# A change to a kernel

A Trainium2 kernel in Tile. Each change is traced through the code before it is run; then its result is given, and at the end why.

## The inputs

From the reference program:

~~~python
D_MODEL = 1024
BATCH = 1
SEQ = 128
DEPTH = 1
DEC_BATCH = 1
DEC_SEQ = 1024
PAST_LEN = 128
GRID_W = 64
N_ATT_HEADS = 8
DIFF_HEAD_DIM = 64
V_HEAD_DIM = 2 * DIFF_HEAD_DIM
QK_WIDTH = N_ATT_HEADS * 2 * DIFF_HEAD_DIM
D_ATT = N_ATT_HEADS * V_HEAD_DIM
D_LRU = 1024
N_LRU_BLOCKS = 8
LRU_BLOCK = D_LRU // N_LRU_BLOCKS
CONV_WIDTH = 4
LRU_C = 8.0
D_MIX = D_ATT + D_LRU
SPLITS = (QK_WIDTH, 2 * QK_WIDTH, 2 * QK_WIDTH + D_ATT, 2 * QK_WIDTH + 2 * D_ATT, 2 * QK_WIDTH + 2 * D_ATT + D_LRU)
D_IN_TOTAL = 2 * QK_WIDTH + 2 * D_ATT + 2 * D_LRU
ROPE_BASE = 10000.0
Q_BLOCK = 128
EPS = 1e-6
kernel_name = "hybrid_diffattn_rglru_prefix_step"
_drawn_inputs = setup_inputs
def setup_inputs(seed: int = 0) -> dict:
    key = jax.random.key(seed)
    ks = jax.random.split(key, 32)
    f32 = jnp.float32
    nrm = lambda k, s, sc: jax.random.normal(k, s, f32) * sc
    a0 = jax.random.uniform(ks[20], (DEPTH, 2, D_LRU), f32, 0.9, 0.999)
    s0 = a0 ** (1.0 / LRU_C)
    return {
        "x_prompt": nrm(ks[0], (BATCH, SEQ, D_MODEL), 1.0),
        "x_sample": nrm(ks[1], (DEC_BATCH, DEC_SEQ, D_MODEL), 1.0),
        "cache_k": nrm(ks[2], (DEC_BATCH, DEPTH, PAST_LEN, N_ATT_HEADS, 2 * DIFF_HEAD_DIM), 1.0),
        "cache_v": nrm(ks[3], (DEC_BATCH, DEPTH, PAST_LEN, N_ATT_HEADS, V_HEAD_DIM), 1.0),
        "state_lru": nrm(ks[4], (DEC_BATCH, DEPTH, 2, D_LRU), 0.5),
        "c": nrm(ks[5], (DEC_BATCH, D_MODEL), 1.0),
        "c_ctx": nrm(ks[6], (D_MODEL,), 1.0),
        "w_ada": nrm(ks[7], (DEPTH, D_MODEL, 3 * D_MODEL), 0.5 * D_MODEL ** -0.5),
        "b_ada": nrm(ks[8], (DEPTH, 3 * D_MODEL), 0.02),
        "g_pre": 1.0 + nrm(ks[9], (DEPTH, D_MODEL), 0.02),
        "w_in": nrm(ks[10], (DEPTH, D_MODEL, D_IN_TOTAL), D_MODEL ** -0.5),
        "lambda_q1": nrm(ks[11], (DEPTH, DIFF_HEAD_DIM), 0.1),
        "lambda_k1": nrm(ks[12], (DEPTH, DIFF_HEAD_DIM), 0.1),
        "lambda_q2": nrm(ks[13], (DEPTH, DIFF_HEAD_DIM), 0.1),
        "lambda_k2": nrm(ks[14], (DEPTH, DIFF_HEAD_DIM), 0.1),
        "g_subln": 1.0 + nrm(ks[15], (DEPTH, V_HEAD_DIM), 0.02),
        "conv_w": nrm(ks[16], (DEPTH, CONV_WIDTH, D_LRU), CONV_WIDTH ** -0.5),
        "conv_b": nrm(ks[17], (DEPTH, D_LRU), 0.02),
        "w_rgate": nrm(ks[18], (DEPTH, 2, N_LRU_BLOCKS, LRU_BLOCK, LRU_BLOCK), LRU_BLOCK ** -0.5),
        "b_rgate": nrm(ks[19], (DEPTH, 2, D_LRU), 0.02),
        "w_igate": nrm(ks[21], (DEPTH, 2, N_LRU_BLOCKS, LRU_BLOCK, LRU_BLOCK), LRU_BLOCK ** -0.5),
        "b_igate": nrm(ks[22], (DEPTH, 2, D_LRU), 0.02),
        "lru_lambda": jnp.log(s0) - jnp.log1p(-s0),
        "w_out": nrm(ks[23], (DEPTH, D_MIX, D_MODEL), D_MIX ** -0.5),
        "g_post": 1.0 + nrm(ks[24], (DEPTH, D_MODEL), 0.02),
    }
def setup_inputs(seed=0):
    import zlib
    import numpy as np
    out = dict(_drawn_inputs(seed))
    spreads = {}
    factors = {'cache_k': 8.0,
     'cache_v': 8.0,
     'state_lru': 3.653,
     'g_pre': 2.991,
     'lambda_q1': 3.533,
     'lambda_k1': 8.0,
     'lambda_q2': 8.0,
     'lambda_k2': 8.0,
     'g_subln': 26.343,
     'b_rgate': 8.0,
     'b_igate': 7.495,
     'g_post': 22.65}
    for name, (base, spread) in spreads.items():
        noise = np.random.default_rng([zlib.crc32(name.encode()), seed]).standard_normal(out[name].shape)
        drawn = base * np.exp(spread * noise) if base else spread * noise
        out[name] = __import__('jax').numpy.asarray(drawn.astype(out[name].dtype))
    for name, factor in factors.items():
        out[name] = (out[name] * factor).astype(out[name].dtype)
    return out
~~~

## The kernel

This version passes the check below. Parts that the changes do not touch are left out, as marked.

~~~python
from contextlib import ExitStack
import numpy as np
import concourse.bass as bass
import concourse.tile as tile
from concourse import mybir
from concourse._compat import with_exitstack
from concourse.masks import make_identity
F32 = mybir.dt.float32
F32R = mybir.dt.float32r
F16 = mybir.dt.float16
I32 = mybir.dt.int32
AF = mybir.ActivationFunctionType
ALU = mybir.AluOpType
AX = mybir.AxisListType
PSUM = bass.MemoryType.PSUM
DRAM = bass.MemoryType.DRAM
P = 128
D = 1024
KT = D // P
NH = 8
HD = 64
CTX = 128
LAT = 1024
T = CTX + LAT
CH = 384
NCH = T // CH
KEYS = CTX + LAT
NT = T // P
UW = 1158
# ... lines 30 to 32 left out
SC = 32.0
LAM_INIT = 0.2
GRID_W = 64
GROUPS = [(8, 9, 10, 11), (12, 13, 14, 15), (0, 1, 2, 3), (4, 5)]
AMONG = (1, 2, 3, 4, 5, 6)
# ... lines 38 to 44 stand in the diff
def wt(n):
    return {4: 1.3}.get(n % 9, 1.0)
def _granules():
    out = dict(BEGIN)
    for count, a, b in SPANS:
        done, phase = 0, 0
        for n in range(a, b + 1):
            left = count - done
            want = count * sum(wt(i) for i in range(a, n + 1)) / sum(wt(i) for i in range(a, b + 1)) - done
            first = 1 if phase == 3 else 0
            if n % 9 == 4 and n > 4:
                first = (4 - phase) % 4
                second = 3 if want > first + 1.5 else 0
            elif phase == 0:
                second = 3
            elif phase == 3:
# ... lines 61 to 64 left out
            if n == NTILES - 1:
                first, second = first + second, 0
# ... lines 67 to 77 left out
VEC_OFF = {}
# ... lines 79 to 84 left out
def hybrid_step_kernel(ctx: ExitStack, tc: tile.TileContext, io):
    nc = tc.nc
    V, S, G, PE = nc.vector, nc.scalar, nc.gpsimd, nc.tensor
    const = ctx.enter_context(tc.tile_pool(name="const", bufs=1))
    dr = ctx.enter_context(tc.tile_pool(name="dr", bufs=1, space=DRAM))
    def f(ap):
        return ap.bitcast(F32)
    def move(out, in_):
# ... lines 93 to 98 stand in the diff
        PE.matmul(out, lhsT=ll, rhs=rh, start=False, stop=stop)
    qs = [dr.tile([P, NT, 4, P], F16, name=f"qs{h}") for h in range(NH)]
    ks = dr.tile([P, NH, 2, T + CTX], F16, name="ks")
    vs = [dr.tile([P, 2, 2, 10, P], F16, name=f"vs{i}") for i in range(NH // 2)]
    sgs = [dr.tile([P, T], F32, name=f"sgs{h}") for h in range(NH)]
    mixg = [dr.tile([P, NT, len(g), 2, P] if i < 2 else [P, len(g), 2, T], F32R, name=f"mix{i}")
            for i, g in enumerate(GROUPS)]
    mix = {kt: mixg[i][:, :, j] if i < 2 else mixg[i][:, j] for i, g in enumerate(GROUPS) for j, kt in enumerate(g)}
    gate_d = dr.tile([2, D], F32, name="gate_d")
    ctx.enter_context(tc.manual_schedule())
    vec = const.tile([P, NVEC], F32, name="vec")
    nc.sync.dma_start(out=vec, in_=io["vecs"])
# ... lines 111 to 113 left out
    ident = const.tile([P, P], F32, name="ident")
    onesf = const.tile([P, P], F32, name="onesf")
    epsc = const.tile([P, 1], F32, name="epsc")
    G.memset(onesf, 1.0)
    G.memset(epsc, EPS)
    make_identity(nc, ident)
    epsh = const.tile([P, NH], F32, name="epsh")
    lam = const.tile([P, 1], F32, name="lam")
# ... lines 122 to 127 stand in the diff
    stout = const.tile([P, 16], F32, name="stout")
    sc1 = const.tile([P, 2, KT], F32, name="sc1")
    sh1 = const.tile([P, 2, KT], F32, name="sh1")
    cs = const.tile([P, KT, 2], F32, name="cs")
    picks = const.tile([P, 2, 2], F32, name="picks")
    pick = const.tile([P, 2, 2], F32R, name="pick")
    G.memset(picks, 0.0)
    for w in range(2):
        G.memset(picks[:, w, w:w + 1], 1.0)
    V.tensor_copy(out=pick, in_=picks)
    def newton(k, x, y, t):
        yi = y.bitcast(I32)
        if k == 1:
            V.tensor_scalar(out=yi, in0=x.bitcast(I32), scalar1=0x7FFFFFFF, scalar2=1, op0=ALU.bitwise_and,
                            op1=ALU.logical_shift_right)
        elif k == 2:
            V.tensor_scalar(out=yi, in0=yi, scalar1=-1, scalar2=0x5EF759DF, op0=ALU.mult, op1=ALU.add)
        elif k % 3 == 0:
            V.tensor_tensor(out=t, in0=y, in1=y, op=ALU.mult)
        elif k % 3 == 1:
            V.tensor_tensor(out=t, in0=t, in1=x, op=ALU.mult)
# ... lines 149 to 154 stand in the diff
    wo_raws = {}
    def load_wo(kt, half):
        if half and kt in (6, 7):
            if kt == 6:
                wo_raws["last"] = kp.tile([P, 2, 512], F32, tag="vt", name="wor67")
# ... lines 160 to 162 left out
        nc.sync.dma_start(out=wo_raws[kt, half], in_=io["w_out"][kt * P:(kt + 1) * P, half * 512:(half + 1) * 512])
    wos = {}
    def split_wo(kt, half, eng=G):
        wh = kp.tile([P, 512], F32R, tag="woh", name=f"woh{kt}_{half}", bufs=8)
        wl = kp.tile([P, 512], F32R, tag="wol", name=f"wol{kt}_{half}", bufs=8)
        S.copy(out=wh, in_=wo_raws[kt, half])
        split_lo(eng, wl, wo_raws[kt, half], wh)
# ... lines 170 to 174 left out
    def load_v(h):
        vts[h] = kp.tile([P, 2, 10, P], F16, tag="vt", name=f"vt{h}")
        nc.sync.dma_start(out=vts[h], in_=vs[h // 2][:, h % 2])
    def load_q(n):
        h, i = tiles[n]
        qts[h, i] = kp.tile([P, 4, P], F16, tag="qt", name=f"qt{h}_{i}", bufs=5)
# ... lines 181 to 185 left out
        move(out=lts[g, t].rearrange("p k s c -> p (k s) c"), in_=src.rearrange("p k s c -> p (k s) c"))
    with ExitStack() as pa:
        psa = pa.enter_context(tc.tile_pool(name="psa", bufs=1, space=PSUM))
        def big(name):
            return psa.tile([P, 3, 512], F32, tag="big", name=name)
# ... lines 191 to 198 stand in the diff
            order.append((20 + n // 2, n % 2))
            if n in AMONG:
                h = AMONG.index(n)
                order.append((12 + h // 2, h % 2))
            if n + 1 < NH:
                order.append((16 + (n + 1) // 2, (n + 1) % 2))
        for pr in range(4):
            order += [(b + pr, m) for b in ((0, 4, 8) if pr else (0, 8, 4)) for m in range(2)]
# ... lines 207 to 233 stand in the diff
        def tick():
# ... lines 235 to 267 stand in the diff
            V.tensor_tensor(out=cs, in0=cs, in1=cond, op=ALU.mult)
            V.tensor_scalar(out=gsub, in0=vcol("g_subln"), scalar1=LAM_INIT - 1.0, scalar2=None, op0=ALU.mult)
            def softplus():
                z, az, ez, s_, s2, pz = (sp.tile([P, 16], F32, name=f"sp{i}") for i in range(6))
                V.tensor_scalar(out=z, in0=vcol("lru_lambda"), scalar1=-1.0, scalar2=None, op0=ALU.mult)
                V.tensor_tensor(out=az, in0=z, in1=vcol("lru_lambda"), op=ALU.min)
                S.activation(out=ez, in_=az, func=AF.Exp)
                V.tensor_scalar(out=s_, in0=ez, scalar1=2.0, scalar2=None, op0=ALU.add)
                V.reciprocal(out=s_, in_=s_)
                V.tensor_tensor(out=s_, in0=s_, in1=ez, op=ALU.mult)
                V.tensor_tensor(out=s2, in0=s_, in1=s_, op=ALU.mult)
                V.memset(pz, 1.0 / 17.0)
                for n in range(15, 0, -2):
                    V.tensor_tensor(out=pz, in0=pz, in1=s2, op=ALU.mult)
                    V.tensor_scalar(out=pz, in0=pz, scalar1=1.0 / n, scalar2=None, op0=ALU.add)
                V.tensor_tensor(out=pz, in0=pz, in1=s_, op=ALU.mult)
                V.tensor_scalar(out=z, in0=z, scalar1=0.0, scalar2=None, op0=ALU.max)
                V.scalar_tensor_tensor(out=z, in0=pz, scalar=2.0, in1=z, op0=ALU.mult, op1=ALU.add)
                V.tensor_scalar(out=spn, in0=z, scalar1=-8.0, scalar2=None, op0=ALU.mult)
                V.tensor_scalar(out=spp, in0=z, scalar1=8.0, scalar2=None, op0=ALU.mult)
            softplus()
# ... lines 289 to 311 stand in the diff
                for i in range(4):
                    PE.transpose(t4[:, i], modr[half, part][:, i * P:(i + 1) * P], ident[0:2, 0:2])
                kk = part * 8 + half * 4
                V.tensor_tensor(out=modT[:, kk:kk + 4], in0=t4,
                                in1=vec[:, ba + kk:ba + kk + 4].unsqueeze(2).to_broadcast([P, 4, 2]), op=ALU.add)
            def scales(half):
                k0 = half * 4
                for w in range(2):
# ... lines 320 to 325 stand in the diff
            def modulate(k, eng=V, hi=S):
                for w, a, b in ((1, 0, CTX), (0, CTX, T)):
                    if eng is V:
                        V.tensor_scalar(out=xt[k][:, a:b], in0=xt[k][:, a:b], scalar1=sc1[:, w, k:k + 1],
                                        scalar2=sh1[:, w, k:k + 1], op0=ALU.mult, op1=ALU.add)
                    else:
                        S.activation(out=xt[k][:, a:b], in_=xt[k][:, a:b], func=AF.Identity, scale=sc1[:, w, k:k + 1],
                                     bias=sh1[:, w, k:k + 1])
                if hi is S:
                    S.copy(out=hTh[k], in_=xt[k])
# ... lines 336 to 410 stand in the diff
            lprod = lamv[:, 0::2, :]
            lsum = const.tile([P, 2], F32, name="lsum")
            nsc = const.tile([P, 1], F32, name="nsc")
            def use():
                V.tensor_tensor(out=lprod, in0=lamv[:, 0::2, :], in1=lamv[:, 1::2, :], op=ALU.mult)
                V.tensor_reduce(out=lsum, in_=lprod, axis=AX.X, op=ALU.add)
                S.activation(out=lsum, in_=lsum, func=AF.Exp)
                V.tensor_tensor(out=lam, in0=lsum[:, 0:1], in1=lsum[:, 1:2], op=ALU.subtract)
                V.tensor_scalar(out=lam, in0=lam, scalar1=LAM_INIT, scalar2=None, op0=ALU.add)
# ... lines 420 to 422 left out
                V.reciprocal(out=nsc, in_=nsc)
# ... lines 424 to 427 left out
        lp = lp_.enter_context(tc.tile_pool(name="lp", bufs=2, reuse_waits="tile"))
        cw0 = VEC_OFF["conv_w"][0]
        cb0 = VEC_OFF["conv_b"][0]
        xp = [lp.tile([P, UW + 3], F32, tag="xp", name=f"xp{i}") for i in range(2)]
        for t_ in xp:
            G.memset(t_[:, 0:1], 0.0)
            G.memset(t_[:, 129:131], 0.0)
# ... lines 435 to 445 stand in the diff
            u = lp.tile([P, UW], F32, tag="u", name=f"u{n}")
            V.tensor_scalar(out=u, in0=x_[:, 0:UW], scalar1=vec[:, cw0 + n:cw0 + n + 1],
                            scalar2=vec[:, cb0 + n:cb0 + n + 1], op0=ALU.mult, op1=ALU.add)
            for j in range(1, 4):
                V.scalar_tensor_tensor(out=u, in0=x_[:, j:j + UW], scalar=vec[:, cw0 + 8 * j + n:cw0 + 8 * j + n + 1],
                                       in1=u, op0=ALU.mult, op1=ALU.add)
            uh = lp.tile([P, UW], F32R, tag="uh", name=f"uh{n}", bufs=1)
            S.copy(out=uh, in_=u)
            blk[n] = {"u": u, "uh": uh}
        def load_gw(n):
            gw = lp.tile([P, 4, P], F32, tag="gw", name=f"gw{n}", bufs=1)
            nc.sync.dma_start(out=gw[:, 0:2], in_=io["w_rgate"][:, n].rearrange("d p c -> p d c"))
            nc.sync.dma_start(out=gw[:, 2:4], in_=io["w_igate"][:, n].rearrange("d p c -> p d c"))
            blk["gw", n] = gw
        def round_gw(n):
            gwh = lp.tile([P, 4, P], F32R, tag="gwh", name=f"gwh{n}", bufs=1)
# ... lines 462 to 471 left out
        def gate(n, d, kind):
# ... lines 473 to 478 left out
            b0 = VEC_OFF["b_igate" if kind else "b_rgate"][0] + 8 * d + n
# ... lines 480 to 504 left out
        def scan(n, d):
# ... lines 506 to 508 left out
            s0 = VEC_OFF["state_lru"][0] + sidx
            step = 1 if d == 0 else -1
            for b0, b1, init in ((0, CTX, 0.0), (ULAT, ULAT + LAT, vec[:, s0:s0 + 1])):
                V.tensor_tensor_scan(out=h_[:, b0:b1][:, ::step], data0=a_[:, b0:b1][:, ::step],
# ... lines 513 to 527 stand in the diff
        def mixed(n):
            sg, hf = blk[n]["sg"], blk[n]["w", 0]
            for a, b, o in ((0, CTX, 0), (CTX, T, ULAT - CTX)):
                V.tensor_tensor(out=sg[:, a:b], in0=sg[:, a:b], in1=hf[:, a + o:b + o], op=ALU.mult)
        def mix_split(n):
            sg = blk[n]["sg"]
            mh = lp.tile([P, T], F32R, tag="a", name=f"lmh{n}")
            ml = lp.tile([P, T], F32R, tag="a", name=f"lml{n}")
            V.tensor_copy(out=mh, in_=sg)
            split_lo(V, ml, sg, mh)
            blk[n]["mix"] = (mh, ml)
# ... lines 539 to 552 stand in the diff
                    blk["q0"] = lp.tile([P, T + CTX], F32, tag="u", name="qfq0")
                qk_chunk(0, 0, blk["q0"], j)
        def qk_chunk(which, h, t_, j):
# ... lines 556 to 563 stand in the diff
        for n in range(NH):
            p = n - 1
            round_gw(n)
            if p >= 0:
# ... lines 568 to 576 left out
                gated(p, 1)
            gaccs = []
            for j in range(NCH):
                acc = small(f"g{n}_{j}")
# ... lines 581 to 595 stand in the diff
            asg = None
            if n in AMONG:
                h = AMONG.index(n)
                haccs = []
                for j in range(NCH):
                    acc = small(f"ga{h}_{j}")
# ... lines 602 to 615 stand in the diff
            gate(n, 0, 0)
            next_chunk(n, 0)
            if p >= 0:
                mixed(p)
# ... lines 620 to 627 left out
        def finish_state():
            nc.sync.dma_start(out=io["o_state"], in_=stout)
# ... lines 630 to 639 left out
        cosT = lp.tile([P, LAT], F32, tag="uh", name="cosT", bufs=1)
# ... lines 641 to 652 left out
        def qk_block(which, h):
            name = f"{'qk'[which]}{h}"
            w_ = T + CTX if which else T
            first = (which, h) == (0, 0)
            t_ = blk["q0"] if first else lp.tile([P, T + CTX], F32, tag="u", name=f"qf{name}")
            unit = qksc[:, which, h:h + 1]
            d = {}
            def squares():
                d["sq"] = lp.tile([P, 1], F32, tag="qsq", name=f"sq{name}")
                junk = lp.tile([P, T + CTX], F32, tag="a", name=f"j{name}")
                S.activation(out=junk[:, :w_], in_=t_[:, :w_], func=AF.Square, accum_out=d["sq"])
            def context_keys():
                tp = small(f"ktp{h}")
                PE.transpose(tp[:, :P], t_[:, :CTX], ident)
                ko = lp.tile([P, P], F32, tag="ko", name=f"ko{h}")
                S.copy(out=ko, in_=tp[:, :P])
                nc.sync.dma_start(out=io["o_k"][:, h * P:(h + 1) * P], in_=ko)
# ... lines 670 to 683 stand in the diff
                rope(t_, name)
            def halves():
                d["hl"] = lp.tile([P, 2, T + CTX], F16, tag="w", name=f"hl{name}")
                hi, lo = (d["hl"][:, x, :w_] for x in range(2))
                S.activation(out=hi, in_=t_[:, :w_], func=AF.Copy, scale=unit)
                V.scalar_tensor_tensor(out=lo, in0=t_[:, :w_], scalar=unit, in1=hi, op0=ALU.mult, op1=ALU.subtract)
            def send():
                for part in range(2):
                    for mp in range(2):
                        half = d["hl"][64 * mp:64 * mp + 64, part]
                        if which:
                            r = 64 * (mp ^ part)
                            nc.sync.dma_start(out=ks[r:r + 64, h, mp], in_=half)
                        else:
                            for r in (slice(0, 64), slice(64, 128)):
                                nc.sync.dma_start(out=qs[h][r, :, 2 * part + mp],
# ... lines 700 to 716 left out
        def v_block(pr):
            vf = [lp.tile([P, 10, P], F32, tag="gs0", name=f"vf{pr}_{m}") for m in range(2)]
            vmx = lp.tile([P, 2, 10], F32, tag="vmx", name=f"vmx{pr}")
            for m in range(2):
                nc.sync.dma_start(out=vf[m][:, 9], in_=io["cache_v"][:, (2 * pr + m) * P:(2 * pr + m + 1) * P])
            def vmax(t):
                for m in range(2):
                    V.tensor_reduce(out=vmx[:, m, t:t + 1], in_=vf[m][:, t], axis=AX.X, op=ALU.max, apply_absolute_value=True)
            hi, lo = wts[place[8 + pr, 0] // 2]
            for t in range(NT):
                acc = small(f"v{pr}_{t}")
                a3 = acc[:, :2 * P].rearrange("p (m c) -> p m c", m=2)
                c = slice(t * P, (t + 1) * P)
# ... lines 730 to 742 stand in the diff
            V.tensor_reduce(out=vm, in_=vmx, axis=AX.X, op=ALU.max)
            vr = lp.tile([2, 1], F32, tag="vr", name=f"vr{pr}")
            vb = lp.tile([2, P], F32, tag="vb", name=f"vb{pr}")
            sgv = lp.tile([P, 2], F32, tag="sgv", name=f"sgv{pr}")
            def peak():
                tp = small(f"vmt{pr}")
                PE.transpose(tp[0:2, :P], vm, ident)
                V.tensor_reduce(out=vr, in_=tp[0:2, :P], axis=AX.X, op=ALU.max)
                V.tensor_scalar(out=vr, in0=vr, scalar1=2.0 ** -100, scalar2=None, op0=ALU.max)
                V.tensor_scalar(out=vr.bitcast(I32), in0=vr.bitcast(I32), scalar1=0x7F800000, scalar2=None,
                                op0=ALU.bitwise_and)
                V.reciprocal(out=vr, in_=vr)
                V.tensor_scalar(out=vb, in0=onesf[0:2], scalar1=vr, scalar2=VSC, op0=ALU.mult, op1=ALU.mult)
            def spread():
                tp = small(f"vmu{pr}")
                PE.transpose(tp[:, 0:2], vb, ident[0:2, 0:2])
# ... lines 759 to 778 left out
        def gate_step(i):
            half, k = divmod(i, KT)
            c = slice(half * 512, (half + 1) * 512)
            if k % 2 == 0:
                grow["raw"] = lp.tile([P, 2, 512], F32, tag="sg", name=f"gwa{i}")
                nc.sync.dma_start(out=grow["raw"], in_=io["w_ada"][k * P:(k + 2) * P, 2 * D + half * 512:2 * D + half * 512 + 512]
                                  .rearrange("(k p) c -> p k c", p=P))
            raw = grow["raw"][:, k % 2]
            def add():
# ... lines 788 to 794 left out
            def split(w):
                s_ = grow["sum"][w]
                both = grow["hl"] = lp.tile([P, 2, 512], F32R, tag="gw", name=f"ghl{half}{w}", bufs=1)
                S.copy(out=both[:, 0], in_=s_)
                split_lo(V, both[:, 1], s_, both[:, 0])
            def total(w):
                if w == 0:
                    grow["acc"] = small(f"gacc{half}")
                acc = grow["acc"]
# ... lines 804 to 806 left out
            def bias():
                acc = grow["acc"]
# ... lines 809 to 820 left out
        for i in range(2 * KT):
            after(20 + 3 * i, (lambda i=i: gate_step(i)))
        for pr in range(NH // 2):
            for m in range(2):
                qk_block(0, 2 * pr + m)
            if pr == 0:
                v_block(pr)
            for m in range(2):
                qk_block(1, 2 * pr + m)
            if pr:
                v_block(pr)
        def g_block(pool, h):
            gaccs = []
            for j in range(NCH):
                acc = small(f"ga{h}_{j}")
# ... lines 836 to 845 stand in the diff
            tick()
        lp_.close()
        kp = ctx.enter_context(tc.tile_pool(name="kp", bufs=2, side="right", reuse_waits="tile"))
        gp_ = pa.enter_context(tc.tile_pool(name="gp", bufs=1, reuse_waits="tile"))
# ... lines 850 to 856 left out
        after(2, lambda: [split_wo(kt, 0, V if kt % 2 else G) for kt in GROUPS[0][:2]])
        after(3, lambda: [split_wo(kt, 0, V if kt % 2 else G) for kt in GROUPS[0][2:]])
# ... lines 859 to 869 left out
    with ExitStack() as pb:
        psb = pb.enter_context(tc.tile_pool(name="psb", bufs=2, space=PSUM, reuse_waits="tile"))
        kb = pb.enter_context(tc.tile_pool(name="kb", bufs=1, reuse_waits="tile"))
# ... lines 873 to 876 left out
        def small(name, tag):
            return psb.tile([P, 512], F32, tag=tag, name=name, bufs=1)
# ... lines 879 to 897 left out
        def out_evac(po, first, t, half, shared=False):
# ... lines 899 to 918 left out
        def scores(n, mp, between=None):
# ... lines 920 to 927 left out
            total = d["sm"] if mp else kqs[h][:, i:i + 1]
# ... lines 929 to 931 left out
            unit = back[:, h:h + 1]
# ... lines 933 to 976 left out
        def pv(n):
# ... lines 978 to 983 left out
            acc = small(f"pv{n}", "pv")
# ... lines 985 to 996 left out
        def gates(h):
            heads[h]["sg"] = kb.tile([P, T], F32, tag="x2", name=f"sga{h}")
# ... lines 999 to 1010 left out
        def scale(h):
# ... lines 1012 to 1015 left out
        def turn_use(out, h, j):
            sg = heads[h]["sg"][:, j * CH:(j + 1) * CH].rearrange("p (i c) -> p i c", i=3)
            V.scalar_tensor_tensor(out=sg, in0=out, scalar=gsub, in1=sg, op0=ALU.mult, op1=ALU.mult)
        def store(h, eng, mo, c):
            sg = heads[h]["sg"][:, c]
# ... lines 1021 to 1171 left out
        def gate_rows():
# ... lines 1173 to 1175 left out
            gb["junk"] = kp.tile([P, D], F32, tag="vt", name="junk")
# ... lines 1177 to 1211 left out
        bank = {"i": 0}
        def whole_unit(t, half, ready=None):
# ... lines 1214 to 1220 left out
        def last_tile(t, before_):
# ... lines 1222 to 1227 left out
            for x, (half, a, b) in enumerate(pieces):
                po = small(f"last{x}", ("po", "pv")[x]) if x < 2 else big(f"last{x}")[:, 0]
                c = slice(half * 512 + a, half * 512 + b)
                acc = acc_o[t][:, c]
# ... lines 1232 to 1288 left out
def _rope_tables():
    half = HD // 2
    nf = half // 2
    inv = (np.float32(10000.0) ** (-np.arange(nf, dtype=np.float32) * np.float32(2.0) / np.float32(half))).astype(np.float32)
# ... lines 1293 to 1304 left out
def _layouts(inputs):
# ... lines 1306 to 1315 left out
    xT = np.concatenate([xp, xs], axis=0).T.reshape(KT, P, T).transpose(1, 0, 2)
# ... lines 1317 to 1334 left out
def kernel(**inputs):
# ... lines 1336 to 1340 left out
    arrays, io = {}, {}
    for name, arr in host.items():
        arrays[f"in_{name}_dram"] = arr
        io[name] = nc.dram_tensor(f"in_{name}_dram", arr.shape, mybir.dt.from_np(arr.dtype), kind="ExternalInput").ap()
    for name, shape in _OUTS:
        io[name] = nc.dram_tensor(f"out_{name}_dram", shape, F32, kind="ExternalOutput").ap()
# ... lines 1347 to 1353 left out
~~~

## The check

Each version is built for the chip and then run in the instruction-level simulator with its race detector on. The run must end, and the outputs must be finite and agree with the reference within bounds. A version can fail by a data race, a semaphore race, a deadlock, NaN or inf, wrong values, a read of memory that it has not written, or a refusal by the build. The simulator fills memory that was never written with NaN and refuses most reads of bytes that still belong to an earlier tile. Tile gives a tile its slot at its first write; tiles of one tag take their slots in the order in which the code first writes them, while other ready work may be reordered; a deadlock over slots is found when the kernel is built.

## Change 1, to the kernel above

~~~diff
--- before.py
+++ after.py
@@ -38,7 +38,6 @@
 LAG = 4
 EVERY = 1
 NTILES = NH * NT
-BYPOOL = (0, 1, 2, 5)
 SOLO = 5
 BEGIN = {0: (4, 0), 1: (0, 4), 2: (4, 0), 3: (4, 4)}
 SPANS = ((124, 4, 48), (72, 49, 71))
@@ -93,6 +92,8 @@
         nc.sync.dma_start(out=f(out), in_=f(in_))
     def split_lo(eng, lo, val, hi):
         eng.tensor_tensor(out=lo, in0=val, in1=f(hi), op=ALU.subtract)
+    def split_lo16(eng, lo, val, hi):
+        eng.tensor_tensor(out=lo, in0=val, in1=hi, op=ALU.subtract)
     def mm3(out, lh, ll, rh, rl, start, stop):
         PE.matmul(out, lhsT=lh, rhs=rh, start=start, stop=False)
         PE.matmul(out, lhsT=lh, rhs=rl, start=False, stop=False)
@@ -122,6 +123,10 @@
     lsig = const.tile([P, 1], F32, name="lsig")
     qksc = const.tile([P, 2, NH], F32, name="qksc")
     back = const.tile([P, NH], F32, name="back")
+    uh = const.tile([P, 2], F32, name="uh")
+    wsq = const.tile([P, 48], F32, name="wsq")
+    wunit = const.tile([P, 48], F32, name="wunit")
+    winv = const.tile([P, 48], F32, name="winv")
     gsub = const.tile([P, 1], F32, name="gsub")
     spn = const.tile([P, 16], F32, name="spn")
     spp = const.tile([P, 16], F32, name="spp")
@@ -149,6 +154,13 @@
         else:
             V.scalar_tensor_tensor(out=y, in0=t, scalar=1.5, in1=y, op0=ALU.add, op1=ALU.mult)
     NEWTON = range(1, 12)
+    def power_of_two(out, total):
+        V.tensor_scalar(out=out, in0=total, scalar1=2.0 ** -60, scalar2=None, op0=ALU.max)
+        bits = out.bitcast(I32)
+        V.tensor_scalar(out=bits, in0=bits, scalar1=0x7FFFFFFF, scalar2=1, op0=ALU.bitwise_and,
+                        op1=ALU.logical_shift_right)
+        V.tensor_scalar(out=bits, in0=bits, scalar1=-1, scalar2=0x663759DF, op0=ALU.mult, op1=ALU.add)
+        V.tensor_scalar(out=bits, in0=bits, scalar1=0x7F800000, scalar2=None, op0=ALU.bitwise_and)
     tiles = [(h, i) for h in range(NH - 1) for i in range(NT)] + [(NH - 1, i) for i in (3, 4, 5, 6, 7, 8, 1, 2, 0)]
     NTL = len(tiles)
     kts, vts, qts, ots, kqs, st = {}, {}, {}, {}, {}, {}
@@ -191,8 +203,8 @@
         def small(name):
             return psa.tile([P, 512], F32, tag="small", name=name, bufs=5)
         hp = pa.enter_context(tc.tile_pool(name="hp", bufs=1))
-        hTh = [hp.tile([P, T], F32R, name=f"hTh{k}") for k in range(KT)]
-        hTl = [hp.tile([P, T], F32R, name=f"hTl{k}") for k in range(KT)]
+        hTh = [hp.tile([P, T], F16, name=f"hTh{k}") for k in range(KT)]
+        hTl = [hp.tile([P, T], F16, name=f"hTl{k}") for k in range(KT)]
         wp = pa.enter_context(tc.tile_pool(name="wp", bufs=2))
         order = [(16, 0)]
         for n in range(NH):
@@ -207,27 +219,53 @@
         order += [(12 + h // 2, h % 2) for h in range(len(AMONG), NH)]
         place = {x: i for i, x in enumerate(order)}
         raws, wts = {}, {}
-        cnt = {"load": 0, "split": 0, "tick": 0}
+        cnt = {"load": 0, "square": 0, "unit": 0, "cast": 0, "tick": 0}
+        junk = wp.tile([P, KT, P], mybir.dt.bfloat16, name="wjunk", bufs=1)
         def w_load():
             i = cnt["load"]
             if i < len(order):
                 pair, m = order[i]
-                raws[i] = wp.tile([P, KT, P], F32, tag="wraw", name=f"wraw{i}", bufs=2)
+                raws[i] = wp.tile([P, KT, P], F32, tag="wraw", name=f"wraw{i}", bufs=4)
                 nc.sync.dma_start(out=raws[i], in_=io["w_in"][2 * pair + m])
                 cnt["load"] += 1
-        def w_split():
-            i = cnt["split"]
-            if i < len(order):
-                if i % 2 == 0:
-                    wts[i // 2] = tuple(wp.tile([P, 2, KT, P], F32R, tag=t, name=f"{t}{i // 2}") for t in ("whi", "wlo"))
-                hi, lo = wts[i // 2]
-                S.copy(out=hi[:, i % 2], in_=raws[i])
-                split_lo(G, lo[:, i % 2], raws[i], hi[:, i % 2])
-                cnt["split"] += 1
-                w_load()
-        def w_next(pair, m):
-            while cnt["split"] < min(len(order), place[pair, m] + 3):
-                w_split()
+        def w_square():
+            i = cnt["square"]
+            S.activation(out=junk, in_=raws[i], func=AF.Square, accum_out=wsq[:, i:i + 1])
+            cnt["square"] += 1
+        def w_unit(bank):
+            i = cnt["unit"]
+            total = bank[:, 400 + i:401 + i]
+            PE.matmul(total, lhsT=onesf, rhs=wsq[:, i:i + 1], start=True, stop=True)
+            power_of_two(wunit[:, i:i + 1], total)
+            cnt["unit"] += 1
+            return i
+        def w_back(i):
+            V.tensor_tensor(out=winv[:, i:i + 1], in0=wunit[:, i:i + 1], in1=uh[:, 0:1], op=ALU.mult)
+            V.reciprocal(out=winv[:, i:i + 1], in_=winv[:, i:i + 1])
+        def w_hi():
+            i = cnt["cast"]
+            if i % 2 == 0:
+                wts[i // 2] = tuple(wp.tile([P, 2, KT, P], F16, tag=t, name=f"{t}{i // 2}") for t in ("whi", "wlo"))
+            S.activation(out=wts[i // 2][0][:, i % 2], in_=raws[i], func=AF.Copy, scale=wunit[:, i:i + 1])
+            cnt["cast"] += 1
+            return i
+        def w_lo(i):
+            hi, lo = wts[i // 2]
+            V.scalar_tensor_tensor(out=lo[:, i % 2], in0=raws[i], scalar=wunit[:, i:i + 1], in1=hi[:, i % 2], op0=ALU.mult,
+                                   op1=ALU.subtract)
+            w_load()
+        def w_ahead(p, bank):
+            while cnt["cast"] < min(len(order), p + 3):
+                w_lo(w_hi())
+            while cnt["unit"] < min(len(order), p + 4):
+                w_back(w_unit(bank))
+            while cnt["square"] < min(len(order), p + 5):
+                w_square()
+        def w_next(pair, m, bank):
+            w_ahead(place[pair, m], bank)
+        def inv(pair, m):
+            i = place[pair, m]
+            return winv[:, i:i + 1]
         later = {}
         def after(d, fn):
             later.setdefault(cnt["tick"] + d, []).append(fn)
@@ -235,33 +273,33 @@
             cnt["tick"] += 1
             for fn in later.pop(cnt["tick"], []):
                 fn()
-        def chunk(acc, pair, m, j, k0=0, k1=KT):
+        def chunk(acc, pair, m, j, ks_=range(KT), first=True, end=True):
             i = place[pair, m]
             hi, lo = wts[i // 2]
             c = slice(j * CH, (j + 1) * CH)
-            for k in range(k0, k1):
-                mm3(acc[:, :CH], hi[:, i % 2, k], lo[:, i % 2, k], hTh[k][:, c], hTl[k][:, c], k == 0, k == KT - 1)
+            for k in ks_:
+                mm3(acc[:, :CH], hi[:, i % 2, k], lo[:, i % 2, k], hTh[k][:, c], hTl[k][:, c], first and k == ks_[0],
+                    end and k == ks_[-1])
         with ExitStack() as stp:
             sp = stp.enter_context(tc.tile_pool(name="sp", bufs=1))
             sw = stp.enter_context(tc.tile_pool(name="sw", bufs=2))
             wa, modr = {}, {}
-            def load_wa(half, part, b0=0, b1=4):
+            def load_wa(half, part, b):
                 c = part * D + half * 512
-                for b in range(b0, b1):
-                    raw = sw.tile([P, 2, 512], F32, tag="wa", name=f"wa{half}{part}{b}", bufs=8)
-                    nc.sync.dma_start(out=raw, in_=io["w_ada"][b * 256:(b + 1) * 256, c:c + 512]
-                                      .rearrange("(k p) c -> p k c", p=P))
-                    wa[half, part, b] = raw
-            load_wa(0, 1)
-            load_wa(0, 0, 0, 2)
+                raw = sw.tile([P, 2, 512], F32, tag="wa", name=f"wa{half}{part}{b}", bufs=8)
+                nc.sync.dma_start(out=raw, in_=io["w_ada"][b * 256:(b + 1) * 256, c:c + 512]
+                                  .rearrange("(k p) c -> p k c", p=P))
+                wa[half, part, b] = raw
             xt = [sp.tile([P, T], F32, name=f"xt{k}") for k in range(KT)]
-            for k in range(KT):
-                nc.sync.dma_start(out=xt[k], in_=io["xT"][:, k])
-            load_wa(0, 0, 2, 4)
-            w_load()
-            load_wa(1, 1)
-            load_wa(1, 0)
-            w_load()
+            what = {"A": (0, 1), "B": (0, 0), "C": (1, 1), "D": (1, 0)}
+            for x in "A0 A1 w A2 A3 D0 D1 x0 B0 x1 x2 B1 x3 x4 B2 x5 C0 x6 x7 D2 D3 B3 C1 C2 C3 w w w".split():
+                if x == "w":
+                    w_load()
+                elif x[0] == "x":
+                    k = int(x[1])
+                    nc.sync.dma_start(out=xt[k], in_=io["xT"][:, k])
+                else:
+                    load_wa(*what[x[0]], int(x[1]))
             ca, cb = VEC_OFF["cond"]
             cond = vec[:, ca:cb].rearrange("p (k w) -> p k w", w=2)
             S.activation(out=cs, in_=cond, func=AF.Sigmoid)
@@ -289,23 +327,36 @@
             ba = VEC_OFF["b_ada"][0]
             gp = vcol("g_pre")
             rb = big("rb")
-            modp = small("modp")
-            modps = {(0, 1): modp, (0, 0): modp, (1, 1): modp}
+            modps = {}
+            for x in "AB":
+                modps[what[x]] = small(f"modp{x}")
+            modps[1, 1], modps[1, 0] = modps[0, 1], modps[0, 0]
             ssq = small("ssq")
             modT = sp.tile([P, 16, 2], F32, name="modT")
             qsum = sp.tile([P, T], F32, name="qsum")
             xc = sp.tile([P, NT], F32, name="xc0")
             yc = sp.tile([P, NT], F32, name="yc0")
             tcol = sp.tile([P, NT], F32, name="tc0")
-            def mod(half, part, b0=0, b1=4):
-                modp = modps[half, part]
-                for b in range(b0, b1):
-                    raw = wa.pop((half, part, b))
-                    for i in range(2):
-                        PE.matmul(modp[0:2], lhsT=cs[:, 2 * b + i], rhs=raw[:, i], start=b == 0 and i == 0,
-                                  stop=b == 3 and i == 1)
+            def mod(half, part, b):
+                raw = wa.pop((half, part, b))
+                for i in range(2):
+                    PE.matmul(modps[half, part][0:2], lhsT=cs[:, 2 * b + i], rhs=raw[:, i], start=b == 0 and i == 0,
+                              stop=b == 3 and i == 1)
+            dsum = [sp.tile([P, 512], F32, name=f"dsum{w}") for w in range(2)]
+            def mod_add(half, part, b):
+                raw = wa.pop((half, part, b))
+                for i in range(2):
+                    for w, s_ in enumerate(dsum):
+                        if b == 0 and i == 0:
+                            V.tensor_scalar(out=s_, in0=raw[:, i], scalar1=cs[:, 0, w:w + 1], scalar2=None, op0=ALU.mult)
+                        else:
+                            V.scalar_tensor_tensor(out=s_, in0=raw[:, i], scalar=cs[:, 2 * b + i, w:w + 1], in1=s_,
+                                                   op0=ALU.mult, op1=ALU.add)
+            def mod_total(half, part):
+                for w in range(2):
+                    PE.matmul(modps[half, part][0:2], lhsT=picks[:, w], rhs=dsum[w], start=w == 0, stop=w == 1)
             def mod_rows(half, part):
-                rows = modr[half, part] = sw.tile([2, 512], F32, tag="rows", name=f"rows{half}{part}", bufs=1)
+                rows = modr[half, part] = sw.tile([2, 512], F32, tag="rows", name=f"rows{half}{part}", bufs=2)
                 S.copy(out=rows, in_=modps[half, part][0:2])
             def mod_turn(half, part):
                 t4 = ssq[:, 16:24].rearrange("p (i c) -> p i c", i=4)
@@ -320,6 +371,19 @@
                     V.scalar_tensor_tensor(out=sc1[:, w, k0:k0 + 4], in0=modT[:, 8 + k0:12 + k0, w], scalar=1.0,
                                            in1=gp[:, k0:k0 + 4], op0=ALU.add, op1=ALU.mult)
                     V.tensor_copy(out=sh1[:, w, k0:k0 + 4], in_=modT[:, k0:k0 + 4, w])
+            hsq = sp.tile([P, 2], F32, name="hsq")
+            hs2 = sp.tile([P, 2, 2, KT // 2], F32, name="hs2")
+            def bounds(half):
+                a, b = (x[:, :, half * 4:half * 4 + 4] for x in (sc1, sh1))
+                V.scalar_tensor_tensor(out=hs2[:, 0], in0=a, scalar=float(D), in1=a, op0=ALU.mult, op1=ALU.mult)
+                V.tensor_tensor(out=hs2[:, 1], in0=b, in1=b, op=ALU.mult)
+                V.tensor_reduce(out=hsq[:, half:half + 1], in_=hs2, axis=AX.XYZ, op=ALU.add)
+            def unit_h():
+                for half in range(2):
+                    PE.matmul(ssq[:, 40:41], lhsT=onesf, rhs=hsq[:, half:half + 1], start=half == 0, stop=half == 1)
+                power_of_two(uh[:, 0:1], ssq[:, 40:41])
+                for x in (sc1, sh1):
+                    V.tensor_scalar(out=x, in0=x, scalar1=uh[:, 0:1], scalar2=None, op0=ALU.mult)
             def normed(k):
                 V.tensor_tensor(out=xt[k].rearrange("p (j c) -> p j c", j=3), in0=xt[k].rearrange("p (j c) -> p j c", j=3),
                                 in1=rb[:, :, :CH], op=ALU.mult)
@@ -336,75 +400,84 @@
                 else:
                     V.tensor_copy(out=hTh[k], in_=xt[k])
             def h_lo(k):
-                split_lo(G if k in BYPOOL else V, hTl[k], xt[k], hTh[k])
+                split_lo16(V, hTl[k], xt[k], hTh[k])
             def sqsum(k):
                 sq = qsum if k == 0 else sw.tile([P, T], F32, tag="sq", name=f"sq{k}", bufs=2)
                 S.activation(out=sq, in_=xt[k], func=AF.Square)
                 if k:
                     V.tensor_tensor(out=qsum, in0=qsum, in1=sq, op=ALU.add)
-            mod(0, 1)
+            A, B, C, D_ = (what[x] for x in "ABCD")
+            for b in range(4):
+                mod(*A, b)
+            w_square()
+            w_unit(ssq)
+            w_lo(w_hi())
+            mod_rows(*A)
+            mod_turn(*A)
+            for b in range(2):
+                mod_add(*D_, b)
             for k in range(KT):
                 sqsum(k)
-                if k == 2:
-                    mod_rows(0, 1)
-            mod(0, 0, 0, 2)
-            mod_turn(0, 1)
-            mod(0, 0, 2, 4)
-            mod_rows(0, 0)
+            for b in range(3):
+                mod(*B, b)
+            mod_add(*D_, 2)
             for t in range(NT):
                 PE.matmul(ssq[:, t:t + 1], lhsT=qsum[:, t * P:(t + 1) * P], rhs=onesf[:, 0:1], start=True, stop=True)
             V.tensor_scalar(out=xc, in0=ssq[:, :NT], scalar1=-0.5 / D, scalar2=-0.5 * EPS, op0=ALU.mult, op1=ALU.add)
             for k in NEWTON:
                 newton(k, xc, yc, tcol)
-            mod(1, 1, 0, 1)
-            mod_turn(0, 0)
+            mod(*B, 3)
             for t in range(NT):
                 PE.matmul(rb[:, t // 3, (t % 3) * P:(t % 3 + 1) * P], lhsT=yc[:, t:t + 1].to_broadcast([P, P]), rhs=ident,
                           start=True, stop=True)
+            mod_rows(*B)
+            mod_add(*D_, 3)
+            mod(*C, 0)
+            mod_turn(*B)
             scales(0)
-            w_split()
-            mod(1, 1, 1, 4)
-            normed(0)
-            modulate(0)
-            normed(1)
-            modulate(1, S)
-            normed(2)
+            bounds(0)
+            mod(*C, 1)
+            mod_total(*D_)
+            mod_rows(*D_)
+            for k in range(4):
+                normed(k)
+            mod(*C, 2)
+            mod_turn(*D_)
+            mod(*C, 3)
+            w_square()
+            w_square()
+            mod_rows(*C)
+            for k in range(4, 6):
+                normed(k)
+            w_unit(ssq)
+            w_unit(ssq)
+            mod_turn(*C)
+            scales(1)
+            bounds(1)
+            unit_h()
+            for k in range(6, KT):
+                normed(k)
+            one = w_hi()
+            accs = [small(f"x0_{j}") for j in range(NCH)]
+            ks_ = [0, 1, 7, 2, 3, 4, 5, 6]
+            modulate(0, hi=V)
             h_lo(0)
-            mod_rows(1, 1)
-            accs = [small(f"x0_{j}") for j in range(NCH)]
-            modps[1, 0] = accs[2]
-            mod(1, 0, 0, 2)
-            modulate(2)
+            for k in range(1, 7):
+                modulate(k, S)
+            for i in range(3):
+                w_back(i)
             h_lo(1)
-            normed(3)
-            h_lo(2)
-            mod_turn(1, 1)
-            modulate(3, S)
-            normed(4)
-            mod(1, 0, 2, 4)
-            normed(5)
-            h_lo(3)
-            mod_rows(1, 0)
-            normed(6)
-            normed(7)
-            chunk(accs[0], 16, 0, 0, 0, 2)
-            mod_turn(1, 0)
-            scales(1)
-            chunk(accs[0], 16, 0, 0, 2, 4)
-            chunk(accs[1], 16, 0, 1, 0, 4)
-            chunk(accs[2], 16, 0, 2, 0, 4)
-            modulate(4, hi=V)
-            modulate(5, S)
-            h_lo(4)
-            h_lo(5)
-            modulate(6, hi=V)
-            modulate(7, S)
+            modulate(7, hi=V)
+            h_lo(7)
+            for k in range(2, 6):
+                h_lo(k)
+            w_lo(one)
             h_lo(6)
-            h_lo(7)
-            w_split()
-            for k in range(4, KT):
+            w_square()
+            for x, k in enumerate(ks_):
                 for j in range(NCH):
-                    chunk(accs[j], 16, 0, j, k, k + 1)
+                    chunk(accs[j], 16, 0, j, [k], x == 0, x == KT - 1)
+            w_ahead(0, ssq)
         def weight():
             lamv = lp.tile([P, 4, HD], F32, tag="lamv", name="lamv", bufs=1)
             nc.sync.dma_start(out=lamv, in_=io["lamv"].to_broadcast([P, 4, HD]))
@@ -435,11 +508,10 @@
             G.memset(t_[:, 1155:UW + 3], 0.0)
         def x_evac(n, j, acc):
             x_ = xp[n % 2]
-            if j == 0:
-                S.copy(out=x_[:, 1:1 + CTX], in_=acc[:, :CTX])
-                S.copy(out=x_[:, 131:131 + CH - CTX], in_=acc[:, CTX:CH])
-            else:
-                S.copy(out=x_[:, 131 + j * CH - CTX:131 + (j + 1) * CH - CTX], in_=acc[:, :CH])
+            unit = inv(16 + n // 2, n % 2)
+            a = j * CH - CTX
+            for o, b, c in ((1, 0, CTX), (131, CTX, CH)) if j == 0 else ((131 + a, 0, CH),):
+                S.activation(out=x_[:, o:o + c - b], in_=acc[:, b:c], func=AF.Copy, scale=unit)
         blk = {}
         def conv(n):
             x_ = xp[n % 2]
@@ -513,15 +585,16 @@
                                      data1=i_[:, b0:b1][:, ::step], initial=init, op0=ALU.mult, op1=ALU.add)
             e0 = CTX - 1 if d == 0 else 0
             V.tensor_copy(out=stout[:, sidx:sidx + 1], in_=h_[:, e0:e0 + 1])
-        def silu(pool, tag, name, accs):
+        def silu(pool, tag, name, accs, unit):
             sg = pool.tile([P, T], F32, tag=tag, name=name) if tag else pool
             for j in range(NCH):
-                S.activation(out=sg[:, j * CH:(j + 1) * CH], in_=accs[j][:, :CH], func=AF.Sigmoid)
+                S.activation(out=sg[:, j * CH:(j + 1) * CH], in_=accs[j][:, :CH], func=AF.Sigmoid, scale=unit)
             return sg
-        def silu_mult(sg, accs):
+        def silu_mult(sg, accs, unit):
             for j in range(NCH):
                 c = slice(j * CH, (j + 1) * CH)
-                V.tensor_tensor(out=sg[:, c], in0=accs[j][:, :CH], in1=sg[:, c], op=ALU.mult)
+                V.scalar_tensor_tensor(out=sg[:, c], in0=accs[j][:, :CH], scalar=unit, in1=sg[:, c], op0=ALU.mult,
+                                       op1=ALU.mult)
         def both(n):
             hf, hb = blk[n]["w", 0], blk[n]["w", 1]
             V.tensor_tensor(out=hf[:, :ULAT + LAT], in0=hf[:, :ULAT + LAT], in1=hb[:, :ULAT + LAT], op=ALU.add)
@@ -539,14 +612,14 @@
         def mix_send(n):
             for i, m in enumerate(blk.pop(n)["mix"]):
                 move(out=mix[KT + n][:, :, i], in_=m.rearrange("p (t c) -> p t c", t=NT))
-        def qk_evac(t_, which, j, acc):
-            S.activation(out=t_[:, j * CH:(j + 1) * CH], in_=acc[:, :CH], func=AF.Copy, scale=1.0 if which else HD ** -0.5)
+        def qk_evac(t_, which, h, j, acc):
+            S.activation(out=t_[:, j * CH:(j + 1) * CH], in_=acc[:, :CH], func=AF.Copy, scale=inv(4 * which + h // 2, h % 2))
         def next_chunk(n, j):
             if n + 1 < NH:
                 acc = small(f"x{n + 1}_{j}")
                 chunk(acc, 16 + (n + 1) // 2, (n + 1) % 2, j)
                 if j == 0:
-                    w_next(16 + (n + 1) // 2, (n + 1) % 2)
+                    w_next(16 + (n + 1) // 2, (n + 1) % 2, acc)
                 x_evac(n + 1, j, acc)
             else:
                 if j == 0:
@@ -556,8 +629,8 @@
             acc = small(f"{'qk'[which]}{h}_{j}")
             chunk(acc, 4 * which + h // 2, h % 2, j)
             if j == 0:
-                w_next(4 * which + h // 2, h % 2)
-            qk_evac(t_, which, j, acc)
+                w_next(4 * which + h // 2, h % 2, acc)
+            qk_evac(t_, which, h, j, acc)
         load_gw(0)
         for j in range(NCH):
             x_evac(0, j, accs[j])
@@ -581,15 +654,15 @@
                 chunk(acc, 20 + n // 2, n % 2, j)
                 gaccs.append(acc)
                 if j == 0:
-                    w_next(20 + n // 2, n % 2)
+                    w_next(20 + n // 2, n % 2, acc)
                     if n + 1 < NH:
                         load_gw(n + 1)
             if p >= 0:
                 roots(p)
-            sg = silu(lp, "sg", f"lsg{n}", gaccs)
+            sg = silu(lp, "sg", f"lsg{n}", gaccs, inv(20 + n // 2, n % 2))
             if p >= 0:
                 driven(p, 0)
-            silu_mult(sg, gaccs)
+            silu_mult(sg, gaccs, inv(20 + n // 2, n % 2))
             blk[n]["sg"] = sg
             if p >= 0:
                 scan(p, 0)
@@ -602,14 +675,14 @@
                     chunk(acc, 12 + h // 2, h % 2, j)
                     haccs.append(acc)
                     if j == 0:
-                        w_next(12 + h // 2, h % 2)
+                        w_next(12 + h // 2, h % 2, acc)
                 asg = lp.tile([P, T], F32, tag="sga", name=f"sg{h}", bufs=1)
-                silu(asg, None, None, haccs)
+                silu(asg, None, None, haccs, inv(12 + h // 2, h % 2))
             if p >= 0:
                 driven(p, 1)
                 scan(p, 1)
             if asg is not None:
-                silu_mult(asg, haccs)
+                silu_mult(asg, haccs, inv(12 + h // 2, h % 2))
                 nc.sync.dma_start(out=sgs[h], in_=asg)
             if p >= 0:
                 both(p)
@@ -670,14 +743,10 @@
             def power():
                 tp = small(f"un{name}")
                 PE.matmul(tp[:, 0:1], lhsT=onesf, rhs=d["sq"], start=True, stop=True)
-                V.tensor_scalar(out=unit, in0=tp[:, 0:1], scalar1=2.0 ** -60, scalar2=None, op0=ALU.max)
-                ui = unit.bitcast(I32)
-                V.tensor_scalar(out=ui, in0=ui, scalar1=0x7FFFFFFF, scalar2=1, op0=ALU.bitwise_and,
-                                op1=ALU.logical_shift_right)
-                V.tensor_scalar(out=ui, in0=ui, scalar1=-1, scalar2=0x663759DF, op0=ALU.mult, op1=ALU.add)
-                V.tensor_scalar(out=ui, in0=ui, scalar1=0x7F800000, scalar2=None, op0=ALU.bitwise_and)
+                power_of_two(unit, tp[:, 0:1])
                 if which:
-                    V.tensor_tensor(out=back[:, h:h + 1], in0=unit, in1=qksc[:, 0, h:h + 1], op=ALU.mult)
+                    V.scalar_tensor_tensor(out=back[:, h:h + 1], in0=unit, scalar=HD ** 0.5, in1=qksc[:, 0, h:h + 1],
+                                           op0=ALU.mult, op1=ALU.mult)
                     V.reciprocal(out=back[:, h:h + 1], in_=back[:, h:h + 1])
             def turned():
                 power()
@@ -730,13 +799,13 @@
                 for k in range(KT):
                     mm3(a3, hTh[k][:, c], hTl[k][:, c], hi[:, :, k], lo[:, :, k], k == 0, k == KT - 1)
                 for m in range(2):
-                    S.copy(out=vf[m][:, t], in_=acc[:, m * P:(m + 1) * P])
+                    S.activation(out=vf[m][:, t], in_=acc[:, m * P:(m + 1) * P], func=AF.Copy, scale=inv(8 + pr, m))
                 vmax(t)
                 if t == 0:
                     for m in range(2):
                         nc.sync.dma_start(out=io["o_v"][:, (2 * pr + m) * P:(2 * pr + m + 1) * P], in_=vf[m][:, 0])
                 if t in (0, 4):
-                    w_next(8 + pr, t // 4)
+                    w_next(8 + pr, t // 4, acc)
                 tick()
             vmax(9)
             vm = lp.tile([P, 2], F32, tag="vm", name=f"vm{pr}")
@@ -836,10 +905,10 @@
                 chunk(acc, 12 + h // 2, h % 2, j)
                 gaccs.append(acc)
                 if j == 0:
-                    w_next(12 + h // 2, h % 2)
+                    w_next(12 + h // 2, h % 2, acc)
                 tick()
-            sg = silu(pool, "sg", f"sg{h}", gaccs)
-            silu_mult(sg, gaccs)
+            sg = silu(pool, "sg", f"sg{h}", gaccs, inv(12 + h // 2, h % 2))
+            silu_mult(sg, gaccs, inv(12 + h // 2, h % 2))
             after(1, lambda: (nc.scalar if h == NH - 1 else nc.sync).dma_start(out=sgs[h], in_=sg))
         g_block(lp, len(AMONG))
         for _ in range(3):
~~~

### Trace

1. The diff in order.
- `BYPOOL` goes; `split_lo16` arrives.
- New const tiles: `uh` [P,2]; `wsq`, `wunit`, `winv` [P,48].
- `power_of_two` is the old code of `power()` as a helper.
- `hTh`/`hTl` become F16; `wraw` goes from 2 to 4 buffers; `whi`/`wlo` become F16; `junk` is bf16.
- `w_split` becomes `w_square`, `w_unit`, `w_hi`, `w_lo`, `w_back`, paced by `w_ahead`.
- `chunk` takes a list of k.
- Startup: new load order, `modpA`/`modpB` banks, `mod_add`/`mod_total`, `bounds`, `unit_h`, new order of stages.
- All evacuations of projections scale by `inv`; `back` gains `HD ** 0.5`.

2. Do 48 columns suffice? `order` holds 1, then 8 + 6 + 7 = 21, giving 22. Four turns of 6 give 46, and heads 6 and 7 give 48. Bank columns run from 400 to 447, inside 512, past `CH` = 384 and past the 256 of the V blocks.

3. Weight pipeline, first trips. The load string has four `w`, so raws 0..3 fill the four slots. `w_square()`, `w_unit(ssq)`, `w_lo(w_hi())` handle piece 0, and the load of raw 4 follows its three readers. Two squares and two units cover pieces 1 and 2. `one = w_hi()` casts 1, `w_lo(one)` loads raw 5, and one more square covers 3. `w_ahead(0, ssq)` then casts 2, makes unit 3 (`wsq[3]` exists) and squares 4 (raw 4 was loaded). Later, at place p, casts reach p+2, units p+3, squares p+4 and loads p+6. Every cast reads a unit made at an earlier call. At the end each is bounded by `len(order)`.

4. Is a `whi` slot overwritten early? At even p, index p+2 opens a pair and displaces pieces p-2 and p-1, whose chunks are already issued. The V block starts at an even place (24 for pr 0, since q takes 22 and 23); its later t read pair p/2, while the new pair displaces p/2 - 1. At t=4 the cast reaches index p+3, in the pair already open. No overwrite.

5. `winv`: the loop `for i in range(3): w_back(i)` follows `unit_h()`, and unit 3 gets its back in `w_ahead`. First reader: `x_evac(0, ...)` with index 0. Every later `inv` index is at or below p+2, with p the place of the last call, below the p+3 already made. In `w_back`, `uh` is the const tile; the `uh` inside `conv` is that function's local. Left-out lines could rebind the name and cannot be checked.

6. Start flag in an occupied bank. `w_unit(bank)` issues `start=True` at column 400+i after chunk j=0 has ended. The Trainium skill's PSUM page says `first_mm` clears bits over the bank, never data, so the finished sums stay readable by `silu` or `x_evac`. No accumulation remains open there: the next chunk has another bank. In `ssq`, the two-step sum at column 40 has no other matmul between its halves. `modpB` has `mod(*B, 3)` apart from b 0..2, but what comes between goes to `ssq`. C in `modpA` is interleaved with `mod_total(*D_)` in `modpB`, and transposes go to `ssq`. Each chain is alone in its bank while open.

7. Slots of `small`, 5 banks: modpA, ssq, modpB, x0_0, x0_1, then x0_2 is the sixth. It needs one release: `mod_rows(*C)` is the last read of modpA and `mod_rows(*D_)` that of modpB, both ahead of the first chunk. The `big` tile has the other three banks.

8. Can the `wa` tag deadlock? Eight slots take A0 A1 A2 A3 D0 D1 B0 B1. Then B2, C0, D2, D3 wait for A0..A3; B3, C1, C2 and C3 for D0, D1, B0 and B1, in the order in which these are freed. A needs only A loads and cond. D0 and D1 are consumed on Vector ahead of the `qsum` adds. B0 and B1 sit on PE before B2, which needs A0 freed. The x6, x7 loads stand behind C0, which needs A1 freed. B3's load needs one of D0, D1, B0 and B1 freed, already done. Nothing waits on a later item; raws 1..3 come last, after C3, and their squares are issued after `mod(*C, 3)`.

9. Is D's modulation computed correctly? `mod_add` visits b 0..3 with `cs[:, 2 * b + i, w:w + 1]`, initialised by `b == 0 and i == 0` for both w. `picks[:, w]` has ones in column w alone, so row w gets the partition sum of `dsum[w]`. `picks` was set by `G.memset`. A and B are turned before `scales(0)`, C and D before `scales(1)`. `rows` has two buffers; D's write follows A's turn.

10. Range of F16. The constant 0x663759DF exceeds the inverse-root constant 0x5F3759DF by 14 exponents, so the unit is at most about 2^14 / sqrt(total), cut to a power of two. A weight piece of 131072 values with variance 1/1024 sums to 128: the unit is 1024, a typical scaled weight 32. For h, a normalised row stays below sqrt(1024) = 32, so |h| is at most sqrt(2) times the root of `D*sc1^2 + sh1^2`. Scaled it stays below about 2.4e4, under 65504. A typical total near 2e7 gives unit 2 and h about 6; lo is about 0.002, and the subnormal step of 6e-8 is negligible against 6. Hi plus lo carries about 22 bits. No overflow, and precision suffices.

11. `bounds` shapes: a and b are [P,2,4], `hs2` [P,2,2,4], reduced over XYZ to [P,1]. Both are taken before `unit_h` scales `sc1` and `sh1` in place, and each `modulate` comes after. `normed` covers 0..3, 4..5, 6..7. `modulate` covers 0, 1..6, 7; `h_lo` 0, 1, 7, 2..5, 6. `ks_` holds all eight, starting with k=0 at x == 0 and stopping at x == 7.

12. Algebra of the scales. x, q, k, V and both silus multiply by 1/(wunit·uh); silu applies it in the sigmoid and in the product. q loses 1/8, and `back` becomes 1/(uk·uq·8), restoring it provided the hidden score lines use only `back`. `scores` shows `unit = back[:, h:h + 1]`; the lines around it are left out. The q unit comes from q's own sum, so its F16 range follows.

13. Operand legality. Activation with a [P,1] scale already appears in `halves`; the ScalarE page gives scale as an immediate or [128,1] pointer. `w_lo` reads SBUF twice, all starting at partition 0. `silu_mult` has one PSUM tensor input. PE pairs in the diff are F16 with F16 or F32 with F32. `junk` is bf16 with the sum going to F32 `wsq`; the activation-tables page says the accumulator adds the fp32 results, so the rounded output is not summed. Whether the builder objects to this bf16 output is not shown. GpSimd never touches PSUM.

14. Space: `hT` shrinks by 36864 bytes, `whi`/`wlo` by 16384; `wraw` grows by 8192, `junk` by 2048, the startup pools by about 6 KiB. The total falls.

15. Weighing: no printed line yields a fault. The riskiest new access is the unit matmul into a bank still to be evacuated, closed by data surviving `first_mm` and by the chunk having stopped. Remaining doubts are the bf16 `junk` with an accumulator output and the hidden score lines. The forecast is a pass.

Verdict before the run: it passes the check (chance of passing: 84 in 100).

### Result

The version passed the check. It also gave the right result on a Trainium2 chip.

## Why change 1 passed

A near version read memory that it had not written, or went out of bounds:

~~~text
RuntimeError: Attempt to read data for sbuf tensor wsq_105 (id: 16) accessed memory that's uninitialized
~~~

From that version to this one:

~~~diff
--- before.py
+++ after.py
@@ -474,4 +474,5 @@
             w_lo(one)
             h_lo(6)
+            w_square()
             for x, k in enumerate(ks_):
                 for j in range(NCH):
~~~

The place most easily broken is the hand-primed weight pipeline before `w_ahead(0, ssq)`. That helper runs casts, then units, then squares: `while cnt["unit"] < min(len(order), p + 4)` precedes `while cnt["square"] < min(len(order), p + 5)`. Startup makes units 0, 1 and 2, so at p = 0 the unit loop makes unit 3 with `PE.matmul(total, lhsT=onesf, rhs=wsq[:, i:i + 1], ...)`. Column 3 must already be written.

Startup squares piece 0, then pieces 1 and 2 after `mod(*C, 3)`, and the `w_square()` after `h_lo(6)` supplies column 3 from raw 3, which the closing `w w w` loads. The call then squares piece 4. From there each call at p squares p+4, and the next call's unit reads that column.

The near version lacks exactly this `w_square()`. Its square count is 3 when unit 3 is made, so the matmul reads an unwritten column of `wsq`. The message names `wsq_105` as uninitialized; it names no instruction, but only `w_unit` reads `wsq`, and column 3 is the only one that it reads there before its square. The deciding rule, that the bytes that a matmul takes as `rhs` must be written before they are read, comes from the check's simulator and the message; the order of the loops comes from the code.

The trace in hindsight. Step 3 decided it: it ran the first trips and closed the exact risk with "one more square covers 3" and "`wsq[3]` exists". Step 15 ranks the unit matmul's PSUM bank as riskiest, while the near version broke on that matmul's `wsq` input. The passing result settles two doubts: the builder accepts the bf16 `junk` with an F32 `accum_out`, and the change of `back` works with the hidden score lines. Step 5's doubt about a rebinding of `uh`, and step 12's on `scores`, rested on left-out lines. The run on the chip was right too.

To carry over. When a pipeline is primed by hand and then handed to a catch-up helper, count each stage at the handover and check that each of the helper's consuming loops finds its input already made, especially where it consumes before it produces.
